# A change to a kernel

A Trainium2 kernel in raw Bass. Each change is traced through the code before it is run; then its result is given, and at the end why.

## The inputs

From the reference program:

~~~python
D_MODEL = 2048
BATCH = 1
SEQ = 256
DEPTH = 2
HEAD_DIM = 128
N_HEADS_A = D_MODEL // HEAD_DIM
N_KV_A = 4
ROT_DIM = HEAD_DIM // 4
IDX_HEADS = 16
IDX_DIM = 64
IDX_ROT = IDX_DIM // 4
TOPK_MAX = 256
N_HEADS_B = D_MODEL // HEAD_DIM
N_KV_B = 4
BLOCK_Q = 128
PLE_DIM = 256
ROPE_THETA = 500000.0
LN_EPS = 1e-5
N_A_LAYERS = DEPTH // 2
N_B_LAYERS = DEPTH - N_A_LAYERS
ALPHA = (2.0 * DEPTH) ** 0.25
BETA = (8.0 * DEPTH) ** -0.25
WIDTH_A = N_HEADS_A * HEAD_DIM
KVW_A = N_KV_A * HEAD_DIM
SPLITS_A = tuple(int(c) for c in np.cumsum([WIDTH_A, KVW_A, KVW_A, WIDTH_A, IDX_HEADS * IDX_DIM, IDX_DIM]))
COLS_A = WIDTH_A + 2 * KVW_A + WIDTH_A + IDX_HEADS * IDX_DIM + IDX_DIM + IDX_HEADS
WIDTH_B = N_HEADS_B * HEAD_DIM
KVW_B = N_KV_B * HEAD_DIM
DEPTH_2 = 1
MIX_WIDTH = D_MODEL
MLA_WIDTH = D_MODEL // 2
HGRN_WIDTH = MIX_WIDTH - MLA_WIDTH
MLA_HEADS = 8
MLA_V_DIM = MLA_WIDTH // MLA_HEADS
MLA_NOPE_DIM = 128
MLA_ROPE_DIM = 64
MLA_Q_RANK = D_MODEL // 4
N_MOD = 6
def setup_inputs(seed=0):
    out = dict(first_inputs(seed))
    for name, value in second_inputs(seed + 1).items():
        if name != "x":
            out[name + "_2"] = value
    return out
def setup_inputs(seed=0):
    import zlib
    import numpy as np
    out = dict(_drawn_inputs(seed))
    spreads = {}
    factors = {'b_mod_2': 3.718,
     'post_mix_g_2': 4.153,
     'pre_mlp_g_2': 4.052,
     'post_mlp_g_2': 4.531,
     'q_norm_g_2': 8.0,
     'kv_norm_g_2': 8.0,
     'hgrn_norm_g_2': 18.612,
     'hgrn_lb_logits_fwd_2': 4.75,
     'hgrn_lb_logits_bwd_2': 4.359}
    for name, (base, spread) in spreads.items():
        noise = np.random.default_rng([zlib.crc32(name.encode()), seed]).standard_normal(out[name].shape)
        drawn = base * np.exp(spread * noise) if base else spread * noise
        out[name] = __import__('jax').numpy.asarray(drawn.astype(out[name].dtype))
    for name, factor in factors.items():
        out[name] = (out[name] * factor).astype(out[name].dtype)
    return out
~~~

## The kernel

This version passes the check below. Parts that the changes do not touch are left out, as marked.

~~~python
from collections import defaultdict, namedtuple
from contextlib import ExitStack
import concourse.bass as bass
from concourse import mybir
F32 = mybir.dt.float32
F32R = mybir.dt.float32r
I32 = mybir.dt.int32
U8 = mybir.dt.uint8
ACT = mybir.ActivationFunctionType
ALU = mybir.AluOpType
AXX = mybir.AxisListType.X
P = 128
RB = 2
T = RB * P
D = 2048
KT = D // P
HD = 128
NH = 16
NKV = 4
GROUP = NH // NKV
# ... lines 21 to 30 left out
HH = 8
# ... lines 32 to 61 left out
MODS_FIRST, MODS_GATE, MODS_MIXER, MODS_LAST = 32, 48, 80, 96
# ... lines 63 to 65 left out
def plan():
    out, v, g, s, m = {}, 0, 0, 0, 0
    for n, (name, units, mods, kq, width) in enumerate(STAGES):
        nxt = STAGES[n + 1][0] if n + 1 < len(STAGES) else None
        q0, t0 = [], []
# ... lines 71 to 82 left out
    at, slots, counts, before = 0, [], [], []
    last, n = [-1] * 4, [0] * 4
    for st in PLAN.values():
# ... lines 86 to 94 left out
    return slots, counts, before, sorted((last[k], k) for k in range(4))
# ... lines 96 to 108 left out
    slots, before, last = [], [], [-1] * (RING + len(SPARE_SLOTS))
    for st in PLAN.values():
# ... lines 111 to 118 left out
def quarter_at(st, u, j):
    return st.q0[u] + j + LEAD[st.mods[u]][j]
# ... lines 121 to 124 left out
def split_tile(m, which, st, u, j, first, last):
    k = slot(st, u, j)
    if k >= RING:
        return m.spare[k - RING][which][:, first:last]
    return (m.hi, m.lo)[which][:, k, first:last]
# ... lines 130 to 134 left out
class Lane:
# ... lines 136 to 138 left out
    def at(self, key="step"):
        return self.base.get(key, 0) + self.n[key]
    def did(self, ins):
        ins.then_inc(self.step, 1)
        self.n["step"] += 1
    def sync(self):
        self.eng.wait_ge(self.step, self.at())
    def link(self, ins):
        self.did(ins)
        self.sync()
    def loop(self, count, per, body, first=0):
# ... lines 150 to 180 left out
def crossed(x, half, flip=False):
# ... lines 182 to 184 left out
    return bass.AP(tensor=x.tensor, offset=x.offset + d, ap=[x.ap[0], [2 * half, x.ap[2][1] // (2 * half)], [plane + half, 2], [1, half]])
# ... lines 186 to 205 left out
def memory(nc, ctx, d, out):
    m = Names()
    def sb(name, shape, dt=F32):
        return ctx.enter_context(nc.sbuf_tensor(name, shape, dt))
    def ps(name, shape):
        return ctx.enter_context(nc.psum_tensor(name, shape, F32))
    def sem(name):
        return ctx.enter_context(nc.semaphore(name))
    arena = nc.alloc_sbuf_tensor("arena", [P, WORDS], F32)
    base = nc.lookup_mloc(arena).addr
    def at(name, word, shape, dt=F32):
# ... lines 217 to 220 left out
        return nc.alloc_sbuf_tensor_at(name, shape, dt, offset=base + 4 * word)
    raw_words = 4 * 4 * 512
    raw_arena = nc.alloc_sbuf_tensor("raw", [P, 4, 2048], F32)
    raw_base = nc.lookup_mloc(raw_arena).addr
    m.raw = raw_arena
    def at_raw(name, word, shape, dt=F32):
        n = 1
        for x in shape[1:]:
            n *= x
# ... lines 230 to 236 stand in the diff
    m.cond = sb("cond_row", [P, D])
    m.spare = [[nc.alloc_sbuf_tensor_at(f"w_{part}_spare_{n}", [P, 2048], F32R, offset=nc.lookup_mloc(m.cond).addr) if word is None
                else at(f"w_{part}_spare_{n}", word, [P, 2048], F32R) for part, word in zip(("high", "low"), words)] for n, words in enumerate(SPARE_SLOTS)]
    m.modc = sb("mod_columns", [P, MOD_TILES])
    m.modr = sb("mod_rows", [64, P])
    m.brow = sb("mod_bias_rows", [64, P])
    m.m_krd = sb("m_k_rope_rows", [P, RB, P])
    m.grow = nc.alloc_sbuf_tensor_at("mod_gain_rows", [64, P], F32, offset=nc.lookup_mloc(m.m_krd).addr)
    m.cs = sb("cos_sin", [P, 2, RB, NROT])
    m.st = sb("stats", [P, RB, 4, 6])
    m.mv = sb("mean_var", [P, 2 * RB, 2])
    m.rstd = sb("rstd", [P, 2 * RB])
    m.msq = sb("mean_square", [P, 2 * RB])
    m.x_sq = sb("x_square_sums", [P, RB, 4])
    m.m_sq = sb("mix_square_sums", [P, RB, 4])
    m.mcol = sb("mlp_norm_columns", [P, 3 * KT])
    m.dummy = sb("credit_word", [P, 1])
# ... lines 254 to 259 left out
    m.x0t = at("x_t", 0, [P, KT, T])
# ... lines 261 to 307 left out
    m.h_kd = nc.alloc_sbuf_tensor_at("h_keys", [P, 2, 4, T], F32, offset=nc.lookup_mloc(m.cond).addr)
# ... lines 309 to 326 left out
    m.h_md = at("h_spans", 18432, [P, 2, 9, P], F32R)
    m.h_mask = at("h_level_masks", 22784, [P, LEVELS - 1, P], U8)
    m.h_ng = at("h_norm_g", 23008, [P, 1])
    m.mix = at("mix", 4096, [P, RB, D])
    m.x_pg = at("x_row_post", 10240, [P, D])
    m.y = at("mlp_sum", 4096, [P, RB, D])
    m.uh = at("u_high", 8192, [P, KT, T], F32R)
    m.ul = at("u_low", 12288, [P, KT, T], F32R)
# ... lines 335 to 342 stand in the diff
    m.res_d = nc.dram_tensor("residual_kept", (T, D), F32).ap()
    m.s_landed = [sem(f"quarter_landed_{j}") for j in range(4)]
    m.s_raw_used = sem("raw_used")
    m.s_w_high = sem("w_high")
    m.s_w_used = sem("w_used")
    m.s_x_high_ready = sem("x_high_ready")
    m.s_x_low_ready = sem("x_low_ready")
    m.s_y_ready = sem("y_ready")
    m.s_const_landed = sem("const_landed")
    m.s_cond_landed = sem("cond_landed")
# ... lines 353 to 356 left out
    m.s_rows2_landed = sem("rows2_landed")
# ... lines 358 to 362 left out
    m.s_cond_ready = sem("cond_ready")
    m.s_mod_turned = sem("mod_turned")
    m.s_mod_row = sem("mod_row")
# ... lines 366 to 458 left out
    m.s_h_a0 = sem("h_own_weights")
    m.s_h_logf = sem("h_logf")
    m.s_h_tr = sem("h_tr")
    m.s_h_qc = sem("h_qc")
    m.s_h_kc = sem("h_kc")
    m.s_h_k1 = sem("h_keys")
    m.s_x_sq = sem("x_squares")
    m.s_mix_added = sem("mix_added")
# ... lines 467 to 472 stand in the diff
    m.s_h_mul = sem("h_mul")
    m.s_h_am = sem("h_am")
    m.s_h_dg = sem("h_dg")
    m.s_h_msk = sem("h_msk")
    m.s_h_off = sem("h_off")
    m.s_h_red = sem("h_red")
    m.s_h_o = sem("h_o")
    m.s_h_oc = sem("h_oc")
    m.s_h_ms1 = sem("h_ms1")
    m.s_h_std = sem("h_std")
    m.s_g_free = [sem(f"product_free_{b}") for b in range(2)]
    m.s_t_full = [sem(f"transposed_full_{b}") for b in range(2)]
    m.s_t_free = [sem(f"transposed_free_{b}") for b in range(2)]
# ... lines 486 to 497 left out
def mod_gains(d, first):
    if first == 0:
        return [(KT, d.pre_mix_g)]
    if first == MODS_FIRST:
        return [(0, d.post_mix_g)]
    return [(0, d.post_mlp_g)]
def rows(ap, n):
    return ap.rearrange("(o n) -> o n", o=1).broadcast_to((P, n))
def scores(m, c):
    w = GROUP * HD
    return m.pb[:, :, 1024 + w * c:1024 + w * c + w], m.b_z11[:, w * c:w * c + w]
# ... lines 509 to 514 stand in the diff
        at = quarter_at(st, u, j)
        if RAW_BEFORE[at] >= 0:
            sp.wait_ge(m.s_raw_used, RAW_BEFORE[at] + 5)
        k = RAW_SLOT[at]
        sp.dma_start(m.raw[:, k, 0:st.kq * st.width], src).then_inc(m.s_landed[k], 16)
    def load_tile(at, src):
        sp.wait_ge(m.s_raw_used, RAW_BEFORE[at] + 5)
        k = RAW_SLOT[at]
        sp.dma_start(m.raw[:, k, :], src).then_inc(m.s_landed[k], 16)
    def load_unit(name, u, after=()):
        st = PLAN[name]
# ... lines 526 to 533 left out
        st = PLAN[name]
# ... lines 535 to 555 left out
    bring(m.cond[:], rows(d.c, D), m.s_cond_landed)
# ... lines 557 to 585 left out
    def c_rows():
        sp.wait_ge(m.s_y_ready, 20)
        sp.wait_ge(m.s_w_used, 4 * PLAN["ple1"].g0 + 8)
# ... lines 589 to 594 left out
    def unit_by_unit(name):
        for u in range(1 if name == "c_f" else 0, PLAN[name].units):
            load_unit(name, u)
            if name == "c_f" and u in (1, 2):
                sp.wait_ge(m.s_w_used, 4 * PLAN["c_f"].g0 + 8)
# ... lines 600 to 602 left out
            if name == "c_f" and u == 3:
                sp.wait_ge(m.s_w_used, 4 * (PLAN["c_f"].g0 + 2) + 4)
# ... lines 605 to 611 left out
    def cond_again():
        sp.wait_ge(m.s_w_used, 4 * (PLAN["mlp"].g0 + 1) + 4 + 2)
# ... lines 614 to 620 left out
    mlp = PLAN["mlp"]
    for u in range(mlp.units):
        load_unit("mlp", u, {(0, 0): x_rows, (2, 3): cond_again})
    sp.wait_ge(m.s_raw_used, RAW_LAST[0][0] + 5)
    sp.wait_ge(m.s_mod_stored, 64)
    bring(m.z_pg[:], rows(m.mod_d[5 * D:6 * D], D), m.s_rows2_landed)
    for rb in range(RB):
# ... lines 628 to 632 left out
    lane = Lane(pool, m.s_pool_step)
# ... lines 634 to 646 left out
def scalar_program(nc, act, m, d):
    lane = Lane(act, m.s_act_step)
    def high(st, u, js=range(4), aside=None):
        n = st.kq * st.width
        for j in js:
            at = quarter_at(st, u, j)
            act.wait_ge(m.s_landed[RAW_SLOT[at]], 16 * RAW_COUNT[at])
            act.wait_ge(m.s_w_used, slot_used(st, u, j))
            act.activation(split_tile(m, 0, st, u, j, 0, n), m.raw[:, RAW_SLOT[at], 0:n], ACT.Copy).then_inc(m.s_w_high, 1)
# ... lines 656 to 659 left out
    def product(st, i, k):
        act.wait_ge(m.s_w_used, 4 * (st.g0 + 2 * i + k) + 8)
        return m.g[:, 2 * k:2 * k + 2, 0:st.width]
    def mod_store(part, first, last):
        act.wait_ge(m.s_mod_row, part)
        act.dma_start(m.mod_d[P * first:P * last].rearrange("(c p) -> c p", p=P), m.modr[0:last - first, :]).then_inc(m.s_mod_stored, 16)
    def mod_bias(first, last):
        act.dma_start(m.brow[0:last - first, :], d.b_mod.rearrange("(c p) -> c p", p=P)[first:last, :]).then_inc(m.s_brow_landed, 16)
        act.wait_ge(m.s_gain_ones, 1)
        for row, gain in mod_gains(d, first):
            act.dma_start(m.grow[row:row + KT, :], gain.rearrange("(c p) -> c p", p=P)).then_inc(m.s_brow_landed, 16)
    def gemm(name, take, next_too=True, late=0, aside=None):
        st = PLAN[name]
# ... lines 673 to 694 left out
    def keep(tile, col, func=ACT.Copy):
        def take(st, i, k):
            src = product(st, i, k)
            act.activation(tile[:, :, bass.ds(col + st.width * (2 * i + k), st.width)], src, func).then_inc(m.s_g_free[k], 1)
# ... lines 699 to 715 left out
    def std(first=0, last=RB):
# ... lines 717 to 727 left out
    for c in range(4):
        act.wait_ge(m.s_xt_landed[c], 16)
        act.activation(m.xh[:, 4 * c:4 * c + 4, :], m.x0t[:, 4 * c:4 * c + 4, :], ACT.Copy).then_inc(m.s_x_high_ready, 1)
        high_unit("a_idx", 0, [c])
    mod_bias(0, MODS_FIRST)
    act.wait_ge(m.s_cond_landed, 16)
    act.activation(m.cond[:], m.cond[:], ACT.Silu).then_inc(m.s_cond_ready, 1)
# ... lines 735 to 739 left out
    def index_aside(b):
        if b == KEYS_AT:
            act.wait_ge(m.s_a_ktp, 1)
            act.activation(m.a_ikt[:], m.u[:, 1, 0:T], ACT.Copy).then_inc(m.s_a_k_copied, 1)
        t = b - DOTS_AT
        if 0 <= t < IDX_PAIRS:
            if t >= 2:
                act.wait_ge(m.s_a_idx_done, t - 1)
            for hh, bank in enumerate((m.t[:, 1, 0:384], m.u[:, 1, 0:384])):
                act.wait_ge(m.s_a_dots, t + 1)
                act.activation(m.a_rl[:, t % 2, hh], bank, ACT.Relu, scale=IDX_D ** -0.5 * IDX_H ** -0.5).then_inc(m.s_a_relu, 1)
        t = b - DOTS_AT + 1
        if 0 <= t < IDX_PAIRS:
            act.wait_ge(m.s_a_iqt, t + 1)
            act.activation(m.a_iqt[:, t % 2], m.t[:, 0, 0:T], ACT.Copy).then_inc(m.s_a_iqc, 1)
# ... lines 755 to 761 left out
    def a_scores_aside(b):
        if b == A_KEYS_AT:
            act.wait_ge(m.s_a_ktp, 2)
            act.activation(m.a_kt[:].rearrange("p (a k) t -> p a (k t)", a=2), m.t[:], ACT.Copy).then_inc(m.s_a_k_copied, 1)
# ... lines 766 to 898 left out
        st = PLAN["ple1"]
# ... lines 900 to 920 left out
    def log_f_high(h):
# ... lines 922 to 926 left out
        act.activation(m.h_lfh[:], lf, ACT.Copy).then_inc(m.s_h_lfh, 1)
    def decays(h, group, dr, banks):
# ... lines 929 to 932 left out
        act.activation(e, banks.rearrange("p b (l t) -> p b l t", l=4), ACT.Exp).then_inc(m.s_h_ex, 1)
    x_banks, y_banks, z_banks = m.g[:, 2:4], m.t, m.u
    def heads_slot(n):
        h, s = divmod(n, 6)
        p = h - 1
        if h < HH and s == 0:
# ... lines 939 to 942 left out
            act.activation(m.h_qt[:], m.u[:, 0, 0:T], ACT.Copy).then_inc(m.s_h_qc, 1)
        if h < HH and s == 1:
            decays(h, 0, 0, x_banks)
        if h < HH and s == 2:
            act.wait_ge(m.s_h_dg, h + 1)
            act.activation(m.h_at[:, h % 2, 0:4:3, :], m.u[:, 0, 0:T].rearrange("p (a t) -> p a t", a=2), ACT.Copy).then_inc(m.s_h_a0, 1)
# ... lines 949 to 955 left out
        if p >= 0 and s == 5:
            bank = m.u[:, 0, 0:T] if p == HH - 1 else m.g[:, 2, 0:T]
            act.wait_ge(m.s_h_o, p + 1)
            act.activation(m.pq[:, :, HD * p:HD * p + HD], bank.rearrange("p (r e) -> p r e", r=RB), ACT.Copy).then_inc(m.s_h_oc, 1)
            for rb in range(RB):
                squares = m.h_kt[:, 1, P * rb:P * rb + P] if p == HH - 1 else m.pf[:, rb, HD * p:HD * p + HD]
                act.activation(squares, bank[:, P * rb:P * rb + P], ACT.Square, accum_out=m.h_ms[:, rb, p:p + 1]).then_inc(m.s_h_sq, 1)
    def by_rows(name, first, tile, func, col, slots, ahead):
        st, done = PLAN[name], first
        for u in range(st.units):
            for j in range(4):
                if j == 3:
                    if func == ACT.Silu:
                        slots(8 * (done + u) + 6)
                    for rb in range(RB):
                        if rb == 0:
                            act.wait_ge(m.s_r_done, done + u + 1)
                        else:
                            act.wait_ge(m.s_w_used, 4 * (st.g0 + u) + 8)
                        act.activation(tile[:, rb, col + st.width * u:col + st.width * (u + 1)], m.g[:, rb, 0:st.width], func).then_inc(m.s_r_free[rb], 1)
# ... lines 976 to 983 left out
        st = PLAN[name]
# ... lines 985 to 998 left out
    def latent_high(q):
        act.wait_ge(m.s_m_pmt, q + 1)
        act.activation(m.xh[:, 2 * q:2 * q + 2, :], latent_banks[q].rearrange("p (k t) -> p k t", k=2), ACT.Copy).then_inc(m.s_m_pmh, 1)
# ... lines 1002 to 1017 left out
    act.activation(m.mq[:].rearrange("p r h e -> p (r h) e")[:, :, NOPE + ROPE:], m.ones[:, 0:ROPE].unsqueeze(1).broadcast_to((P, RB * MH, ROPE)),
                   ACT.Copy, scale=0.0).then_inc(m.s_m_pad, 1)
    high_unit("uq", 0, [3])
    for j in range(4):
        act.wait_ge(m.s_w_used, 4 * uq.g0 + 4 + j + 1)
        act.activation(m.mq[:, :, 2 * j:2 * j + 2, 0:NOPE + ROPE],
                       m.g[:, 2 * (j % 2):2 * (j % 2) + 2, 0:384].rearrange("p r (h e) -> p r h e", h=2), ACT.Copy).then_inc(m.s_g_free[j % 2], 1)
# ... lines 1025 to 1031 left out
    for j in range(4):
        act.wait_ge(m.s_w_used, 4 * ukv.g0 + 4 + j + 1)
        act.activation(m.mkv[:, :, 512 * j:512 * j + 512], m.g[:, 2 * (j % 2):2 * (j % 2) + 2, :], ACT.Copy).then_inc(m.s_g_free[j % 2], 1)
# ... lines 1035 to 1040 left out
    def mla_slot(n):
        if n == 0:
            act.wait_ge(m.s_m_krt_t, 1)
            act.activation(m.m_krt[:], m.u[:, 1, 0:T], ACT.Copy).then_inc(m.s_m_krt_c, 1)
            for c, bank in enumerate((m.t[:, 0], m.t[:, 1], m.u[:, 0], m.u[:, 1])):
                act.wait_ge(m.s_m_ktp, c + 1)
                act.activation(m.m_ktt[:, 2 * c:2 * c + 2, :], bank.rearrange("p (h t) -> p h t", h=2), ACT.Copy).then_inc(m.s_m_ktc, 1)
        h, odd = divmod(n - MLA_FIRST_SLOT, 2)
        if 0 <= h < MH and not odd:
            act.wait_ge(m.s_m_qtp, h + 1)
            act.activation(m.m_qt[:].rearrange("p a t -> p (a t)"), m.t[:, 0, :], ACT.Copy).then_inc(m.s_m_qtc, 1)
        if 0 <= h - 1 < MH and not odd:
            act.wait_ge(m.s_m_ptp, h)
            act.activation(m.m_pt[:].rearrange("p a t -> p (a t)"), m.u[:, 0, :], ACT.Copy).then_inc(m.s_m_ptc, 1)
        if 0 <= h - 2 < MH and not odd:
            act.wait_ge(m.s_m_ogt, h - 1)
            act.activation(m.xh[:, h - 2, :], m.u[:, 1, T:2 * T], ACT.Copy).then_inc(m.s_m_xh, 1)
# ... lines 1058 to 1065 left out
    for b in range(8):
        u, j = divmod(b, 4)
        for rb in range(RB):
            mla_slot(2 * b + rb)
        if b % 2:
            k = (b // 2) % 2
            act.wait_ge(m.s_w_used, 4 * (oh.g0 + u) + 4 + j + 1)
            act.activation(m.mix[:, :, 512 * (b // 2):512 * (b // 2) + 512], m.g[:, 2 * k:2 * k + 2, :], ACT.Copy).then_inc(m.s_g_free[k], 1)
        st, v = (oh, b + 3) if b + 3 < 8 else (om, b - 5)
# ... lines 1075 to 1083 left out
    def mix_squares(rb, c):
        if rb == 0:
            act.wait_ge(m.s_mix_added, c + 1)
        else:
            act.wait_ge(m.s_g_free[c % 2], om.s0 // 2 + 3 + c // 2)
# ... lines 1089 to 1091 left out
        act.activation(thrown, m.mix[:, rb, 512 * c:512 * c + 512], ACT.Square, accum_out=m.m_sq[:, rb, c:c + 1]).then_inc(m.s_mix_sq, 1)
    def row_columns(i):
        rb, c = ROWS_FOUR[i]
# ... lines 1095 to 1104 left out
    def row_squares(rb, chunks=range(4)):
        for c in chunks:
            act.wait_ge(m.s_x_added, 4 * rb + c + 1)
            act.activation(m.mix[:, rb, 512 * c:512 * c + 512], m.res[:, rb, 512 * c:512 * c + 512], ACT.Square, accum_out=m.x_sq[:, rb, c:c + 1]).then_inc(m.s_x_sq, 1)
    mix_squares(0, 0)
    high_unit("mlp", 0, [0])
    mod_bias(MODS_MIXER, MODS_LAST)
# ... lines 1112 to 1135 left out
    mlp = PLAN["mlp"]
    def mlp_high(q, k, js=range(4)):
        high(mlp, 8 * q + k, js)
    def squares(q, k):
        act.wait_ge(m.s_w_used, 4 * (mlp.g0 + 8 * q + k) + 8)
        lane.did(act.activation(m.ur[:, k % 2], m.g[:, 2 * (k % 2):2 * (k % 2) + 2, :], ACT.Relu))
        act.wait_ge(m.s_act_step, lane.at())
        act.activation(m.ur[:, k % 2], m.ur[:, k % 2], ACT.Square).then_inc(m.s_g_free[k % 2], 1)
    def u_high(q, k):
        for half in range(2):
            b = (mlp_t0 + half) % 2
            act.wait_ge(m.s_t_full[b], (mlp_t0 + half) // 2 + 4 * q + k + 1)
# ... lines 1148 to 1175 stand in the diff
def vector_program(nc, dve, m, d):
    lane = Lane(dve, m.s_dve_step)
    stt = dve.scalar_tensor_tensor
    def low(st, u, js=range(4), aside=None):
        n = st.kq * st.width
        for j in js:
            at = quarter_at(st, u, j)
            dve.wait_ge(m.s_w_high, 4 * (st.g0 + u) + j + 1)
            hi, lo = (split_tile(m, which, st, u, j, 0, n) for which in range(2))
            dve.tensor_tensor(lo, m.raw[:, RAW_SLOT[at], 0:n], hi.bitcast(F32), ALU.subtract).then_inc(m.s_raw_used, 1)
            tile = tile_at(st, u, j)
            if tile:
                mod_tile(*tile)
            if aside:
                aside(j)
    def low_unit(name, u, js=range(4), aside=None):
        low(PLAN[name], u, js, aside)
    def mod_tile(tile, at):
        dve.wait_ge(m.s_landed[RAW_SLOT[at]], 16 * RAW_COUNT[at])
        w = m.raw[:, RAW_SLOT[at], :]
        stt(w, w, 1.0, m.cond[:], ALU.mult, ALU.mult, accum_out=m.modc[:, tile:tile + 1]).then_inc(m.s_raw_used, 1)
    def mod_rows(part, first, last):
# ... lines 1198 to 1204 left out
        dve.memset(m.grow[:], 1.0).then_inc(m.s_mod_row, 1)
    def product_done(st, i, k):
        dve.wait_ge(m.s_w_used, 4 * (st.g0 + 2 * i + k) + 8)
    def gemm(name, take=None, next_too=True, late=0, aside=None):
        st = PLAN[name]
        def by(u):
            return aside and (lambda j: aside(4 * u + j + 4 - RING))
# ... lines 1212 to 1231 left out
    def low_columns(k0, uses):
        for q in range(uses):
# ... lines 1234 to 1236 left out
            dve.tensor_tensor(m.xl[:, k, :], m.t[:, n % 2, :].rearrange("p (k t) -> p k t", k=2), m.xh[:, k, :].bitcast(F32), ALU.subtract)\
               .then_inc(m.s_t_free[n % 2], 1)
            lane.n["T"] += 1
            lane.n["xh"] += 1
    def head_columns(k0, uses):
        for q in range(uses):
# ... lines 1243 to 1245 left out
            stt(m.xl[:, k, :], m.t[:, n % 2, :].rearrange("p (k t) -> p k t", k=2), m.h_ng[:], m.xh[:, k, :].bitcast(F32), ALU.mult, ALU.subtract)\
               .then_inc(m.s_t_free[n % 2], 1)
# ... lines 1248 to 1250 left out
        st = PLAN[name]
# ... lines 1252 to 1254 left out
    def rope(x, heads, half, rates, rb, tmp, out=None):
# ... lines 1256 to 1264 left out
    def inverse_std(first=0, last=RB):
# ... lines 1266 to 1268 left out
    def row_low(items, i):
        rb, c = items[i]
# ... lines 1271 to 1273 left out
        dve.tensor_tensor(m.xl[:, k, t], m.t[:, n % 2, :].rearrange("p (k t) -> p k t", k=4), m.xh[:, k, t].bitcast(F32), ALU.subtract)\
           .then_inc(m.s_t_free[n % 2], 1)
# ... lines 1276 to 1278 left out
        for rb in range(RB):
# ... lines 1280 to 1289 left out
    def chunk(c):
        return slice(512 * c, 512 * c + 512)
# ... lines 1292 to 1317 left out
    for c in range(4):
        k = slice(4 * c, 4 * c + 4)
        dve.wait_ge(m.s_x_high_ready, c + 1)
        dve.tensor_tensor(m.xl[:, k, :], m.x0t[:, k, :], m.xh[:, k, :].bitcast(F32), ALU.subtract).then_inc(m.s_x_low_ready, 1)
# ... lines 1322 to 1326 left out
    for rb in range(RB):
# ... lines 1328 to 1337 left out
    dve.wait_ge(m.s_cond_ready, 1)
# ... lines 1339 to 1341 left out
    for rb in range(RB):
# ... lines 1343 to 1349 left out
    blocks = (slice(0, P), slice(P, 384))
# ... lines 1351 to 1376 left out
    for n, (first, heads) in enumerate(((NH, NKV), (0, NH))):
        for rb in range(RB):
# ... lines 1379 to 1381 left out
    def biased(c):
        dve.wait_ge(m.s_a_zc, 4 * (2 * c + 2))
        lg0, lg1 = logits(m, c)
        for lg, first, last in ((lg0, 0, P), (lg1, P, 384)):
# ... lines 1386 to 1388 left out
        dve.tensor_reduce(m.a_nm[:, c, 1], lg1, AXX, ALU.max, negate=True).then_inc(m.s_a_nmax, 1)
# ... lines 1390 to 1393 left out
    def head_low(bank, h):
        xl, xh = (x[:, bass.ds(h, 1), :].rearrange("p k t -> p (k t)") for x in (m.xl, m.xh))
        return dve.tensor_tensor(xl, m.t[:, bank, T:2 * T], xh.bitcast(F32), ALU.subtract)
    def group_low(c, high_ready, done):
        dve.wait_ge(high_ready, c + 1)
        xl, xh = (x[:, GROUP * c:GROUP * c + GROUP, :].rearrange("p (a k) t -> p a (k t)", a=2) for x in (m.xl, m.xh))
        dve.tensor_tensor(xl, m.pairs[c][:, :, :], xh.bitcast(F32), ALU.subtract).then_inc(done, 1)
# ... lines 1401 to 1434 left out
        gemm(name_out, add, late=2)
# ... lines 1436 to 1626 left out
    def decayed(h, group):
        dve.wait_ge(m.s_h_ex, 4 * h + 2 * group + 2)
        for l in range(4):
            half = P >> (4 * group + l)
# ... lines 1631 to 1641 left out
    def heads_slot(n):
# ... lines 1643 to 1654 left out
        if p >= 0 and s == 3:
            banks = m.u if p == HH - 1 else m.t
# ... lines 1657 to 1661 left out
            chosen(p, 6, 3, banks).then_inc(m.s_h_red, 1)
# ... lines 1663 to 1711 left out
    def latent_low(q):
        dve.wait_ge(m.s_m_pmh, q + 1)
        k = slice(2 * q, 2 * q + 2)
        dve.tensor_tensor(m.xl[:, k, :], latent_banks[q].rearrange("p (k t) -> p k t", k=2), m.xh[:, k, :].bitcast(F32), ALU.subtract).then_inc(m.s_m_pml, 1)
# ... lines 1716 to 1738 left out
    for rb in range(RB):
# ... lines 1740 to 1755 left out
    for rb in range(RB):
# ... lines 1757 to 1765 left out
    def mla_slot(n):
# ... lines 1767 to 1781 left out
        if 0 <= h - 2 < MH and not odd:
            c = h - 2
            dve.wait_ge(m.s_m_xh, c + 1)
            dve.tensor_tensor(m.xl[:, c, :], m.u[:, 1, T:2 * T], m.xh[:, c, :].bitcast(F32), ALU.subtract).then_inc(m.s_m_done, 1)
    dve.wait_ge(m.s_mcol_landed, 16)
    lane.link(dve.tensor_tensor(m.mcol[:, 0:2 * KT], m.mcol[:, 0:2 * KT], m.modc[:, MODS_GATE:MODS_MIXER], ALU.add))
    stt(m.mcol[:, KT:2 * KT], m.mcol[:, KT:2 * KT], 1.0, m.mcol[:, 2 * KT:3 * KT], ALU.add, ALU.mult).then_inc(m.s_mcol, 1)
# ... lines 1789 to 1796 left out
    def add_mix(b):
        k = b % 2
        dve.wait_ge(m.s_w_used, 4 * om.g0 + 4 + b + 1)
        x = m.mix[:, :, chunk(b % 4)]
        dve.tensor_tensor(x, x, m.g[:, 2 * k:2 * k + 2, :], ALU.add).then_inc(m.s_g_free[k], 1)
        dve.wait_ge(m.s_g_free[k], (om.s0 + b) // 2 + 2)
    def add_row(c, rb):
# ... lines 1804 to 1807 left out
        else:
            dve.wait_ge(m.s_w_used, 4 * om.g0 + 8 + c + 1)
# ... lines 1810 to 1813 left out
    for k in range(2):
        dve.wait_ge(m.s_g_free[k], om.s0 // 2 + 1)
# ... lines 1816 to 1829 left out
    def first(rb):
        dve.wait_ge(m.s_mix_sq, 4 * rb + 4)
        mean_of(m.m_sq, rb)
    def added(rb, c):
        x = m.res[:, rb, chunk(c)]
        stt(x, m.mix[:, rb, chunk(c)], m.rstd[:, rb:rb + 1], x, ALU.mult, ALU.add).then_inc(m.s_x_added, 1)
# ... lines 1836 to 1838 left out
    def scaled(rb, c):
        dve.tensor_scalar(m.mix[:, rb, chunk(c)], m.res[:, rb, chunk(c)], m.rstd[:, rb:rb + 1], None, ALU.mult).then_inc(m.s_y_ready, 1)
        lane.n["y"] += 1
    def columns_low(i):
        rb, c = ROWS_FOUR[i]
# ... lines 1844 to 1846 left out
        dve.tensor_tensor(m.xl[:, k, t], m.h_cols[:, n % 2, :].rearrange("p (k t) -> p k t", k=4), m.xh[:, k, t].bitcast(F32), ALU.subtract)\
           .then_inc(m.s_t_free[n % 2], 1)
# ... lines 1849 to 1904 left out
    columns_low(6)
    columns_low(7)
    mlp = PLAN["mlp"]
    t0, x0 = lane.n["T"], lane.n["xh"]
    def hidden_low(q, k):
        for half in range(2):
            b = (t0 + half) % 2
            dve.wait_ge(m.s_x_high_ready, x0 + 8 * q + 2 * k + half + 1)
# ... lines 1913 to 1956 stand in the diff
        if rb == 0:
            dve.wait_ge(m.s_first_rows, 4)
        else:
            dve.wait_ge(m.s_w_used, 4 * (mlp.g0 + mlp.units) + 4)
        lane.link(dve.tensor_tensor(y, y, m.g[:, 2 + rb, :], ALU.add))
        lane.link(dve.bn_stats(m.st[:, rb, 3, :], y))
        lane.link(dve.bn_aggr(m.mv[:, rb, :], m.st[:, rb, 0:4, :]))
        row_mean_square(rb)
        lane.did(dve.tensor_tensor(y, y, m.z_pg[:, chunk(3)], ALU.mult))
        inverse_std(rb, rb + 1)
        for c in range(4):
            x = m.res[:, rb, chunk(c)]
            stt(x, m.y[:, rb, chunk(c)], m.rstd[:, rb:rb + 1], x, ALU.mult, ALU.add).then_inc(m.s_mlp_done, 1)
def tensor_program(nc, pe, m, d):
    lane = Lane(pe, m.s_pe_step)
    def quarter(st, u, j, pair, x0, first, last, xh=m.xh, xl=m.xl, middle=None):
        pe.wait_ge(m.s_raw_used, quarter_at(st, u, j) + 5)
        for kk in range(st.kq):
            if middle and kk == st.kq // 2:
                middle()
# ... lines 1977 to 1983 stand in the diff
        ins.then_inc(m.s_w_used, 1)
    def half(st, u, j, bank, rb, x0, first, last, between=None, xh=m.xh, xl=m.xl):
        for kk in range(st.kq):
            if between and kk in between:
                between[kk]()
            hi, lo = (split_tile(m, which, st, u, j, st.width * kk, st.width * kk + st.width) for which in range(2))
            for n, (x, w) in enumerate(((xh, hi), (xh, lo), (xl, hi))):
                ins = pe.matmul(bank[:, 0:st.width], x[:, x0 + kk, P * rb:P * rb + P], w,
                                start=first and kk == 0 and n == 0, stop=last and kk == st.kq - 1 and n == 2)
        return ins
    def unit(st, u, half_s, pair, xh=m.xh, xl=m.xl, aside=None):
        pe.wait_ge(m.s_g_free[pair], half_s + 1)
        for j in range(4):
            quarter(st, u, j, pair, 4 * j, j == 0, j == 3, xh, xl)
            if aside:
                aside(j)
    def row_by_row(between, alone):
        def last(st, u, half_s, pair, aside, xh=m.xh, xl=m.xl):
            pe.wait_ge(m.s_g_free[pair], half_s + 1)
            for j in range(4 - alone):
                quarter(st, u, j, pair, 4 * j, j == 0, False, xh, xl)
                if aside:
                    aside(j)
            for j in range(4 - alone, 4):
                pe.wait_ge(m.s_raw_used, quarter_at(st, u, j) + 5)
                ins = half(st, u, j, m.g[:, 2 * pair], 0, 4 * j, False, j == 3, xh=xh, xl=xl)
                if aside:
                    aside(j)
            ins.then_inc(m.s_first_rows, 1)
            for j in range(4 - alone, 4):
                half(st, u, j, m.g[:, 2 * pair + 1], 1, 4 * j, False, j == 3, between if j == 3 else None, xh=xh, xl=xl).then_inc(m.s_w_used, 1)
        return last
    def gemm(name, after=None, first=None, aside=None, last=None):
        st = PLAN[name]
        def pair(i, first=None):
            for k in range(2):
                if first and k == 0:
                    first(st)
                elif last and 2 * i + k == st.units - 1:
                    last(st, 2 * i + k, st.s0 // 2 + i, k, aside and (lambda j: aside(4 * (2 * i + k) + j)))
                else:
                    unit(st, 2 * i + k, st.s0 // 2 + i, k, aside=aside and (lambda j: aside(4 * (2 * i + k) + j)))
# ... lines 2026 to 2029 left out
    def mod_turn(first, last):
        n = last - first
        pe.transpose(m.u[0:n, 0, 0:P], m.modc[:, first:last], m.ident).then_inc(m.s_mod_turned, 1)
    def bank_for_columns():
        n = lane.n["T"]
        pe.wait_ge(m.s_t_free[n % 2], n // 2 + 1)
        lane.n["T"] += 1
        return n % 2
    def blocks(b, src):
# ... lines 2039 to 2050 left out
    def arriving(x, y_total, per_chunk):
# ... lines 2052 to 2061 left out
        def go(st):
            pe.wait_ge(m.s_g_free[0], st.s0 // 2 + 1)
            for c in range(4):
                for b in range(2):
                    pe.wait_ge(m.s_t_free[b], (n + 2 * c + 2 + 1 - b) // 2 + 1)
# ... lines 2067 to 2077 left out
    def rows_arriving(x, items, turns, first=(0, 2), kept_rows=False):
# ... lines 2079 to 2090 left out
        def go(st):
            if n is None:
                begin()
            if not kept_rows:
                pe.wait_ge(m.s_g_free[0], st.s0 // 2 + 1)
            for i, (rb, c) in enumerate(items):
                if kept_rows and (rb, c) == (1, 0):
                    pe.wait_ge(m.s_g_free[0], st.s0 // 2 + 1)
                pe.wait_ge(m.s_t_free[(n + i) % 2], (n + i) // 2 + 2)
                pe.wait_ge(m.s_raw_used, quarter_at(st, 0, c) + 5)
                between = {at: (lambda nth=nth: turn(nth)) for at, nth in turns[i]} if i in turns else None
                ins = half(st, 0, c, m.g[:, rb], rb, 4 * c, c == 0, c == 3, between)
                if (1 - rb, c) in items[:i]:
                    ins.then_inc(m.s_w_used, 1)
            lane.n["y"] += len(items)
        return {first[0]: begin, first[1]: lambda: turn(1)}, go
    def columns_split():
        n = lane.n["T"]
        for b in range(2):
            pe.wait_ge(m.s_t_free[b], (n + 1 - b) // 2 + 1)
# ... lines 2111 to 2114 left out
    def first_columns(st):
        pe.wait_ge(m.s_g_free[0], st.s0 // 2 + 1)
# ... lines 2117 to 2176 left out
    def probs_transposed(c):
        pe.wait_ge(m.s_a_p, 2 * GROUP * (c + 1))
        lg0, lg1 = logits(m, c)
        for n, (lg, first) in enumerate(((lg0, 0), (lg1, 0), (lg1, P))):
            i = 3 * c + n
            if i < 4:
                pe.wait_ge(m.s_g_free[i // 2], (gate.s0 + gate.units) // 2 + 1)
# ... lines 2184 to 2186 left out
    def attend_group(c, probs, v, ready, split, done):
# ... lines 2188 to 2190 left out
        banks = m.pairs[c]
# ... lines 2192 to 2225 left out
    def norm_and_embed(name_out, name_ple, layer, first, last=None):
# ... lines 2227 to 2275 left out
        first, second = m.b_sp[c], m.b_sp2[c]
# ... lines 2277 to 2336 left out
    def heads_slot(n):
        h, s = divmod(n, 6)
        p = h - 1
        if h < HH and s == 0:
            pe.wait_ge(m.s_h_ex, 4 * h)
            if h == 0:
                pe.wait_ge(m.s_mod_row, 2)
# ... lines 2344 to 2347 left out
        if h < HH and s == 1:
# ... lines 2349 to 2352 left out
            if h == 0:
                pe.wait_ge(m.s_g_free[1], (hq.s0 + hq.units) // 2 + 1)
# ... lines 2355 to 2397 left out
    def by_rows(name, first, slots):
        st = PLAN[name]
        for u in range(st.units):
            for j in range(4):
                pe.wait_ge(m.s_raw_used, quarter_at(st, u, j) + 5)
                for rb in range(RB):
# ... lines 2404 to 2406 left out
                    if rb:
                        ins.then_inc(m.s_w_used, 1)
# ... lines 2409 to 2429 left out
    for rb in range(RB):
# ... lines 2431 to 2437 left out
    for st, x0 in ((uq, 0), (ukv, 4)):
        for j in range(4):
# ... lines 2440 to 2445 left out
            pe.wait_ge(m.s_g_free[j % 2], (st.s0 + j) // 2 + 1)
# ... lines 2447 to 2457 left out
    def mla_slot(n):
        if n == 0:
            pe.wait_ge(m.s_m_ready, 1)
            pe.wait_ge(m.s_m_pad, 1)
            for k in range(2):
                pe.wait_ge(m.s_g_free[k], (ukv.s0 + 4) // 2 + 1)
# ... lines 2464 to 2501 left out
    for b in range(8):
        u, j = divmod(b, 4)
        k = (b // 2) % 2
        if b % 2 == 0:
            pe.wait_ge(m.s_g_free[k], (oh.s0 + b // 2) // 2 + 1)
        pe.wait_ge(m.s_raw_used, quarter_at(oh, u, j) + 5)
        for rb in range(RB):
            ins = half(oh, u, j, m.g[:, 2 * k + rb], rb, 8 + 4 * (b % 2), b % 2 == 0, b % 2 == 1)
            if rb:
                ins.then_inc(m.s_w_used, 1)
# ... lines 2512 to 2514 left out
    for j in range(4):
        k = j % 2
        pe.wait_ge(m.s_g_free[k], (om.s0 + j) // 2 + 1)
        pe.wait_ge(m.s_raw_used, quarter_at(om, 0, j) + 5)
        for rb in range(RB if j < 2 else 1):
            ins = half(om, 0, j, m.g[:, 2 * k + rb], rb, 0, True, j < 2)
            if rb:
                ins.then_inc(m.s_w_used, 1)
# ... lines 2523 to 2526 left out
    for j in range(4):
        pe.wait_ge(m.s_raw_used, quarter_at(om, 1, j) + 5)
        half(om, 1, j, m.g[:, MIX_BANKS[0][j]], 0, 4, j < 2, True).then_inc(m.s_om_rows, 1)
    mlp = PLAN["mlp"]
    t0 = lane.n["T"] + 8
    turn_t, turn_y = lane.n["T"], lane.n["y"]
    def turn(i):
        rb, c = ROWS_FOUR[i]
# ... lines 2535 to 2539 left out
    for j in (2, 3):
        pe.wait_ge(m.s_mix_added, j - 1)
        half(om, 0, j, m.g[:, MIX_BANKS[1][j]], 1, 0, True, False).then_inc(m.s_w_used, 1)
    early = {2: {0: lambda: turn(0), 2: lambda: turn(1)}, 3: {2: lambda: turn(2)}}
    for j in range(4):
        if j < 2:
            pe.wait_ge(m.s_mix_added, 3 + j)
        half(om, 1, j, m.g[:, MIX_BANKS[1][j]], 1, 4, j < 2, True, early.get(j)).then_inc(m.s_w_used, 1)
    def first(st):
        for rb in range(RB):
            for u in range(2):
                pe.wait_ge(m.s_g_free[u], st.s0 // 2 + rb)
                for c in range(4):
                    if u == 0:
                        i = 4 * rb + c
                        pe.wait_ge(m.s_t_free[(turn_t + i) % 2], (turn_t + i) // 2 + 2)
                    if rb == 0:
                        pe.wait_ge(m.s_raw_used, quarter_at(st, u, c) + 5)
                    between = {at: (lambda nth=nth: turn(nth)) for at, nth in TURNS_MLP.get((u, rb, c), ())}
                    ins = half(st, u, c, m.g[:, 2 * u + rb], rb, 4 * c, c == 0, c == 3, between)
                    if rb:
                        ins.then_inc(m.s_w_used, 1)
        lane.n["y"] += len(ROWS_FOUR)
    def hidden_columns(q, k):
        pe.wait_ge(m.s_g_free[k % 2], mlp.s0 // 2 + 4 * q + k // 2 + 2)
        for half in range(2):
# ... lines 2566 to 2596 stand in the diff
    s, t = i[:, None], i[None, :]
    const = np.concatenate([np.eye(P), np.ones((P, P)), np.where(t <= s, 0.0, NEG), np.where(s < t, 0.0, NEG), s >= t, s // KT == 1], axis=1)
    def inverse(base, half):
        return 1.0 / np.float32(base) ** (np.arange(half, dtype=np.float32) / np.float32(half))
    rates = np.tile(np.concatenate([inverse(500000.0, ROT_A), inverse(500000.0, ROT_I), inverse(10000.0, ROT_M)]), (P, 1))
    tau, spans = s, np.zeros((P, 2, 9, P))
    def span(mid, right):
        fwd = np.where(right, (mid <= tau) & (tau <= t), (t < tau) & (tau < mid))
        bwd = np.where(right, (mid <= tau) & (tau < t), (t <= tau) & (tau < mid))
        return fwd, bwd
    def level(l):
        half = P >> l
        return span(t // (2 * half) * (2 * half) + half, t % (2 * half) >= half)
    order = [span(P, np.zeros((1, P), bool))] + [level(l) for l in range(1, 4)]
    order += [span(0, np.ones((1, P), bool))] + [level(l) for l in range(4, LEVELS)]
    for n, pair in enumerate(order):
        for dr in range(2):
            spans[:, dr, n] = pair[dr]
# ... lines 2615 to 2618 left out
def packed(inputs):
    import numpy as np
    def quarters(w, col, units, width):
        k = w.reshape(4, 4, P, w.shape[1])[:, :, :, col:col + units * width].reshape(4, 4, P, units, width)
        return k.transpose(3, 0, 2, 1, 4).reshape(units, 4, P, 4 * width)
    def pieces(w, width):
        k = w.reshape(w.shape[0] // P, P, 4, width).transpose(2, 1, 0, 3)
# ... lines 2626 to 2696 left out
~~~

## The check

Each version is built for the chip and then run in the instruction-level simulator with its race detector on. The run must end, and the outputs must be finite and agree with the reference within bounds. A version can fail by a data race, a semaphore race, a deadlock, NaN or inf, wrong values, a read of memory that it has not written, or a refusal by the build. The simulator fills memory that was never written with NaN and refuses most reads of bytes that still belong to an earlier tile. The race detector takes semaphore waits and drains, with what follows from them, as order. Queue order serves between TensorE's matmuls and transposes, except in the row-tile case below; on another engine it does not order a compute instruction's write after an earlier compute instruction's read, whatever the distance. It also counts as data races, when nothing orders them, two engines on one PSUM bank and 32-partition quadrant, reads included; two matmuls from different row tiles of one tiling mode into one bank and quadrant; and two Pool instructions in which different Q7 cores both read or both write the same 16 partitions, the cores being counted from each operand's start partition. A wait on an engine's compute instruction covers its earlier compute instructions. Most reads of SBUF or PSUM bytes last written under another tensor's name are refused, padding included.

## Change 1, to the kernel above

~~~diff
--- before.py
+++ after.py
@@ -230,7 +230,8 @@
         assert word + n <= raw_words, (name, word + n)
         return nc.alloc_sbuf_tensor_at(name, shape, dt, offset=raw_base + 4 * word)
     m.hi, m.lo = sb("w_high", [P, RING, 2048], F32R), sb("w_low", [P, RING, 2048], F32R)
-    m.xh, m.xl = sb("x_high", [P, KT, T], F32R), sb("x_low", [P, KT, T], F32R)
+    m.xx = sb("x_high_and_low", [P, 2, KT, T], F32R)
+    m.xh, m.xl = m.xx[:, 0], m.xx[:, 1]
     m.const = sb("const", [P, NCONST])
     m.ident, m.ones = m.const[:, C_IDENT:C_IDENT + P], m.const[:, C_ONES:C_ONES + P]
     m.tri, m.late, m.ge = (m.const[:, c:c + P] for c in (C_TRI, C_LATE, C_GE))
@@ -335,8 +336,8 @@
     m.ur = at("u_rows", 16384, [P, 2, RB, 512])
     m.z_pg = at_raw("z_row_post", 2048 * RAW_LAST[0][1], [P, D])
     m.g = ps("products", [P, 4, 512])
-    m.t = ps("transposed", [P, 2, 512])
-    m.u = ps("aside", [P, 2, 512])
+    m.tu = ps("aside", [P, 4, 512])
+    m.t, m.u = m.tu[:, 0:2], m.tu[:, 2:4]
     m.h_cols = m.u
     m.pairs = [m.u, m.t, m.u, m.g[:, 2:4, :]]
     m.mod_d = nc.dram_tensor("mod_row", (6 * D,), F32).ap()
@@ -467,6 +468,10 @@
     m.s_mix_sq = sem("mix_squares_summed")
     m.s_mcol_landed = sem("mlp_columns_landed")
     m.s_mcol = sem("mlp_columns")
+    m.s_up_sum = sem("hidden_columns_summed")
+    m.s_up_high = sem("hidden_columns_high")
+    m.s_up_low = sem("hidden_columns_low")
+    m.s_down_added = sem("mlp_products_added")
     m.s_x_added = sem("x_added")
     m.s_h_d = sem("h_d")
     m.s_h_ex = sem("h_ex")
@@ -509,6 +514,12 @@
 def logits(m, c):
     w = GROUP * HD
     return m.pa[:, 0, w * c:w * c + w].rearrange("p (h t) -> p h t", h=GROUP), m.a_l1[:, GROUP * c:GROUP * c + GROUP, :]
+def hidden_blocks(m, k):
+    return m.ur[:, k % 2].rearrange("p r (a t) -> p (r a) t", a=2)
+def up_banks(m, k):
+    return m.g[:] if k % 2 else m.tu[:]
+def down_banks(m, k):
+    return (m.t, m.u, m.g[:, 0:2], m.g[:, 2:4])[k - 4]
 def sync_program(nc, sp, m, d, out):
     lane = Lane(sp, m.s_pe_step)
     def load_quarter(st, u, j, src):
@@ -1148,28 +1159,42 @@
             act.activation(m.uh[:, 4 * k + 2 * half:4 * k + 2 * half + 2, :], m.t[:, b, :].rearrange("p (k t) -> p k t", k=2), ACT.Copy)\
                .then_inc(m.s_x_high_ready, 1)
     mlp_t0 = lane.n["T"]
+    def first_quarter():
+        for k in range(8):
+            if k == 4:
+                mlp_high(0, 5, [0])
+                u_high(0, 3)
+                mlp_high(0, 5, [1, 2])
+            elif k == 0:
+                mlp_high(0, 2, range(3))
+            elif k > 1:
+                mlp_high(0, k + 1, range(3))
+            if k < 4:
+                squares(0, k)
+            if 1 <= k <= 3:
+                u_high(0, k - 1)
+            if k:
+                mlp_high(0, k + 1, [3])
+            if k == 1:
+                act.wait_ge(m.s_cond_landed, 32)
+                act.activation(m.cond[:], m.cond[:], ACT.Silu).then_inc(m.s_cond_ready, 1)
+    def hidden_squares(q, k):
+        u = m.ur[:, k % 2]
+        act.wait_ge(m.s_up_sum, 4 * (q - 1) + k + 1)
+        lane.link(act.activation(u, u, ACT.Relu))
+        lane.link(act.activation(u, u, ACT.Square))
+        act.activation(m.uh[:, 4 * k:4 * k + 4, :], hidden_blocks(m, k), ACT.Copy).then_inc(m.s_up_high, 1)
     def quarter(q, last):
         for k in range(8):
-            if k == 4:
-                mlp_high(q, 5, [0])
-                u_high(q, 3)
-                mlp_high(q, 5, [1, 2])
-            elif (q, k) == (0, 0):
-                mlp_high(0, 2, range(3))
-            elif (q, k) != (0, 1) and (k < 7 or not last):
+            if k < 7 or not last:
                 mlp_high(q, k + 1, range(3))
+                if last and k == 4:
+                    mod_store(3, MODS_MIXER, MODS_LAST)
+                mlp_high(q, k + 1, [3])
             if k < 4:
-                squares(q, k)
-            if last and k == 4:
-                mod_store(3, MODS_MIXER, MODS_LAST)
-            if 1 <= k <= 3:
-                u_high(q, k - 1)
-            if (q, k) > (0, 0) and (k < 7 or not last):
-                mlp_high(q, k + 1, [3])
-            if (q, k) == (0, 1):
-                act.wait_ge(m.s_cond_landed, 32)
-                act.activation(m.cond[:], m.cond[:], ACT.Silu).then_inc(m.s_cond_ready, 1)
-    for q in range(4):
+                hidden_squares(q, k)
+    first_quarter()
+    for q in range(1, 4):
         quarter(q, q == 3)
     for rb in range(RB):
         std(rb, rb + 1)
@@ -1913,44 +1938,62 @@
             s = slice(4 * k + 2 * half, 4 * k + 2 * half + 2)
             dve.tensor_tensor(m.ul[:, s, :], m.t[:, b, :].rearrange("p (k t) -> p k t", k=2), m.uh[:, s, :].bitcast(F32), ALU.subtract)\
                .then_inc(m.s_t_free[b], 1)
+    def first_quarter():
+        for k in range(8):
+            if k == 2:
+                dve.wait_ge(m.s_cond_ready, 2)
+            if k == 4:
+                low(mlp, 5, [0])
+                hidden_low(0, 3)
+                low(mlp, 5, [1, 2])
+            elif k == 0:
+                low(mlp, 2, range(3))
+            elif k > 1:
+                low(mlp, k + 1, range(3))
+            if 1 <= k <= 3:
+                hidden_low(0, k - 1)
+            if k:
+                low(mlp, k + 1, [3])
+            if k >= 4:
+                dve.wait_ge(m.s_w_used, 4 * (mlp.g0 + k) + 8)
+                dve.tensor_copy(m.y[:, :, chunk(k - 4)], m.g[:, 2 * (k % 2):2 * (k % 2) + 2, :]).then_inc(m.s_g_free[k % 2], 1)
+    def hidden_sum(q, k):
+        banks = up_banks(m, k)
+        dve.wait_ge(m.s_w_used, 4 * (mlp.g0 + 8 * q + k) + 8)
+        dve.tensor_reduce(hidden_blocks(m, k), banks.rearrange("p b (a t) -> p b t a", a=2), AXX, ALU.add).then_inc(m.s_up_sum, 1)
+    def hidden_columns_low(q, k):
+        dve.wait_ge(m.s_up_high, 4 * (q - 1) + k + 1)
+        blocks = slice(4 * k, 4 * k + 4)
+        dve.tensor_tensor(m.ul[:, blocks, :], hidden_blocks(m, k), m.uh[:, blocks, :].bitcast(F32), ALU.subtract).then_inc(m.s_up_low, 1)
     def hidden_quarter(q, last):
         for k in range(8):
-            if (q, k) == (0, 2):
-                dve.wait_ge(m.s_cond_ready, 2)
-            if k == 4:
-                low(mlp, 8 * q + 5, [0])
-                hidden_low(q, 3)
-                low(mlp, 8 * q + 5, [1, 2])
-            elif (q, k) == (0, 0):
-                low(mlp, 2, range(3))
-            elif (q, k) != (0, 1) and (k < 7 or not last):
-                low(mlp, 8 * q + k + 1, range(3))
+            if last and k == 7:
+                dve.wait_ge(m.s_rows2_landed, 48)
+                lane.sync()
+                for c in range(3):
+                    gain_chunk(c)
+                return
+            low(mlp, 8 * q + k + 1, range(3))
+            if k < 4:
+                hidden_sum(q, k)
+            else:
+                dve.wait_ge(m.s_w_used, 4 * (mlp.g0 + 8 * q + k) + 8)
+                y = m.y[:, :, chunk(k - 4)]
+                dve.tensor_tensor(y, y, down_banks(m, k), ALU.add).then_inc(m.s_down_added, 1)
+                if last:
+                    dve.wait_ge(m.s_down_added, 4 * (q - 1) + k - 3)
+                    for rb in range(RB):
+                        lane.did(dve.bn_stats(m.st[:, rb, k - 4, :], m.y[:, rb, chunk(k - 4)]))
+            low(mlp, 8 * q + k + 1, [3])
+            if k < 4:
+                hidden_columns_low(q, k)
             if last and k == 3:
                 mod_rows(3, MODS_MIXER, MODS_LAST)
-            if 1 <= k <= 3:
-                hidden_low(q, k - 1)
-            if (q, k) > (0, 0) and (k < 7 or not last):
-                low(mlp, 8 * q + k + 1, [3])
-            if k >= 4:
-                if last and k == 7:
-                    dve.wait_ge(m.s_rows2_landed, 48)
-                    lane.sync()
-                    for c in range(3):
-                        gain_chunk(c)
-                    return
-                dve.wait_ge(m.s_w_used, 4 * (mlp.g0 + 8 * q + k) + 8)
-                y = m.y[:, :, chunk(k - 4)]
-                products = m.g[:, 2 * (k % 2):2 * (k % 2) + 2, :]
-                ins = dve.tensor_tensor(y, y, products, ALU.add) if q else dve.tensor_copy(y, products)
-                ins.then_inc(m.s_g_free[k % 2], 1)
-                if last:
-                    dve.wait_ge(m.s_g_free[k % 2], mlp.s0 // 2 + 4 * q + k // 2 + 2)
-                    for rb in range(RB):
-                        lane.did(dve.bn_stats(m.st[:, rb, k - 4, :], m.y[:, rb, chunk(k - 4)]))
     def gain_chunk(c):
         y = m.y[:, :, chunk(c)]
         lane.did(dve.tensor_tensor(y, y, m.z_pg[:, chunk(c)].unsqueeze(1).broadcast_to((P, RB, 512)), ALU.mult))
-    for q in range(4):
+    first_quarter()
+    for q in range(1, 4):
         hidden_quarter(q, q == 3)
     for rb in range(RB):
         y = m.y[:, rb, chunk(3)]
@@ -1977,7 +2020,7 @@
             for rb in range(RB):
                 a = slice(P * rb, P * rb + P)
                 hi, lo = (split_tile(m, which, st, u, j, st.width * kk, st.width * kk + st.width) for which in range(2))
-                bank = m.g[:, 2 * pair + rb, 0:st.width]
+                bank = (m.g[:, 2 * pair + rb] if pair < 2 else m.tu[:, 2 * pair - 4 + rb])[:, 0:st.width]
                 for n, (x, w) in enumerate(((xh, hi), (xh, lo), (xl, hi))):
                     ins = pe.matmul(bank, x[:, x0 + kk, a], w,
                                     start=first and kk == 0 and n == 0, stop=last and kk == st.kq - 1 and n == 2)
@@ -2566,31 +2609,61 @@
             b = (t0 + half) % 2
             pe.wait_ge(m.s_t_free[b], (t0 + half) // 2 + 4 * q + k + 1)
             blocks(b, lambda kt, rb: m.ur[:, k % 2, rb, T * half + P * kt:T * half + P * kt + P])
-    def hidden_quarter(q, first=None, last=False):
-        for k in range(8):
+    def first_quarter():
+        first(mlp)
+        hidden_columns(0, 0)
+        for k in range(2, 8):
             xs = (m.xh, m.xl) if k < 4 else (m.uh, m.ul)
-            if first and k == 0:
-                first(mlp)
-            elif first and k == 1:
-                pass
-            elif k == 4:
-                pe.wait_ge(m.s_g_free[0], mlp.s0 // 2 + 4 * q + 3)
+            if k == 4:
+                pe.wait_ge(m.s_g_free[0], mlp.s0 // 2 + 3)
                 for j in range(4):
                     if j == 2:
-                        hidden_columns(q, 3)
+                        hidden_columns(0, 3)
                     for half in range(2):
-                        pe.wait_ge(m.s_t_free[(t0 + half) % 2], (t0 + half) // 2 + 4 * q + j + 2)
-                    quarter(mlp, 8 * q + 4, j, 0, 4 * j, j == 0, j == 3, m.uh, m.ul)
-            elif last and k == 7:
-                row_by_row(None, 2)(mlp, 8 * q + k, mlp.s0 // 2 + 4 * q + k // 2, k % 2, None, *xs)
+                        pe.wait_ge(m.s_t_free[(t0 + half) % 2], (t0 + half) // 2 + j + 2)
+                    quarter(mlp, 4, j, 0, 4 * j, j == 0, j == 3, m.uh, m.ul)
             else:
-                unit(mlp, 8 * q + k, mlp.s0 // 2 + 4 * q + k // 2, k % 2, *xs)
-            if 1 <= k <= 3:
-                hidden_columns(q, k - 1)
-            if last and k == 3:
-                mod_turn(MODS_MIXER, MODS_LAST)
-    for q in range(4):
-        hidden_quarter(q, None if q else first, q == 3)
+                unit(mlp, k, mlp.s0 // 2 + k // 2, k % 2, *xs)
+            if k <= 3:
+                hidden_columns(0, k - 1)
+    def hidden_up(q, k):
+        if k >= 2:
+            pe.wait_ge(m.s_up_sum, 4 * (q - 1) + k - 1)
+        elif q > 1:
+            pe.wait_ge(m.s_down_added, 4 * (q - 2) + 2 * k + 2)
+        elif k == 1:
+            for b in range(2):
+                pe.wait_ge(m.s_g_free[b], mlp.s0 // 2 + 5)
+        banks = up_banks(m, k)
+        for j in range(4):
+            pe.wait_ge(m.s_raw_used, quarter_at(mlp, 8 * q + k, j) + 5)
+            for kk in range(4):
+                x = 4 * j + kk
+                for b in range(4):
+                    hi, lo = (split_tile(m, which, mlp, 8 * q + k, j, 512 * kk + P * b, 512 * kk + P * b + P) for which in range(2))
+                    pe.matmul(banks[:, b, :].rearrange("p (a t) -> p a t", a=2), hi, m.xx[:, :, x, :], start=x == 0, stop=False)
+                    ins = pe.matmul(banks[:, b, 0:T], lo, m.xh[:, x, :], start=False, stop=x == KT - 1)
+            ins.then_inc(m.s_w_used, 1)
+    def hidden_down(q, k, last):
+        pe.wait_ge(m.s_up_sum, 4 * (q - 1) + (3 if k < 6 else 4))
+        if last and k == 5:
+            pe.wait_ge(m.s_mod_row, 3)
+        if last and k == 7:
+            row_by_row(None, 2)(mlp, 8 * q + k, mlp.s0 // 2 + 4, 1, None, m.uh, m.ul)
+            return
+        for j in range(4):
+            if k == 4:
+                pe.wait_ge(m.s_up_low, 4 * (q - 1) + j + 1)
+            quarter(mlp, 8 * q + k, j, (2, 3, 0, 1)[k - 4], 4 * j, j == 0, j == 3, m.uh, m.ul)
+    first_quarter()
+    for q in range(1, 4):
+        for k in range(4):
+            hidden_up(q, k)
+        if q == 3:
+            pe.wait_ge(m.s_up_sum, 4 * (q - 1) + 3)
+            mod_turn(MODS_MIXER, MODS_LAST)
+        for k in range(4, 8):
+            hidden_down(q, k, q == 3)
 def shape_constants():
     import numpy as np
     i = np.arange(P)
~~~

### Trace

1. The hunks, in order.
   - `xh`/`xl` become views of one tensor `xx` [P, 2, KT, T].
   - `t`/`u` become views of one 4-bank PSUM tensor `tu`.
   - Four semaphores are added: `s_up_sum`, `s_up_high`, `s_up_low`, `s_down_added`.
   - Helpers `hidden_blocks`, `up_banks` (odd k: `g`, even k: `tu`) and `down_banks` (t, u, g0:2, g2:4) are added.
   - ACT: `first_quarter` keeps the old path for q=0, and `hidden_squares` serves q=1..3.
   - DVE: the same split, with `hidden_sum` and `hidden_columns_low`; products are added from `down_banks`.
   - PE `quarter`: pairs 2 and 3 select `tu`.
   - PE: `hidden_up` uses weights as the stationary operand, and `hidden_down` follows.

2. Space and views. PSUM was 4+2+2 banks and is now 4+4 = 8 of 8. SBUF does not grow. `m.tu[:, 0:2]` gives [P,2,512], and every printed use slices or rearranges it. Hidden lines might look up the address of `m.xh` or `m.t`; they are left out, so nothing is concluded from them.

3. Is first_quarter the old q=0 path? ACT k=0: high(2, 0..2), squares(0). k=1: squares(1), u_high(0), high(2,[3]), cond Silu. k=4: high(5,[0]), u_high(3), high(5,[1,2]), then [3]. k=7: high(8, all). DVE k=2 waits `s_cond_ready` 2 first, and k≥4 copies to y. PE: first, columns 0, unit 2, columns 1, unit 3, columns 2, then unit 4 with columns 3 inside, then 5..7. All match the removed code at q=0.

4. Arithmetic of `hidden_up`. For x=4j+kk and b=0..3, `hi` is columns 512kk+128b..+128, so the stationary operand is [128,128]. The moving operand `m.xx[:, :, x, :]` is [P,2,256], 512 columns, one full bank of fp32. Half 0 gets hi·xh, half 1 gets hi·xl, and the second matmul adds lo·xh to half 0. Together these are the three old products. Does the start flag hurt? By the Trainium skill's PSUM page a starting matmul clears the bits of its bank and sets those of its columns. The starting one at x=0 covers all 512 columns and precedes lo in TensorE order. Each b has its own bank, so no group clears another. The matmul with `stop` writes only half 0, and that page says the flag has no observable effect on hardware.

5. The reduction. `banks.rearrange("p b (a t) -> p b t a")` over X gives [P,4,256]. `hidden_blocks` views `ur[:, k%2]` as [P,4,256] contiguously. Block 4k+b is hidden column 512k+128b, as the old `T*half + P*kt` placed block 4k+2half+kt. The input is one PSUM tensor and the output is fp32 SBUF, legal on VectorE. Relu, Square and Copy are separated by `lane.link`, so the in-place passes are ordered.

6. `tu` on entry to q=1. Does up(1,0) meet a late reader? It has no wait of its own. PE in unit 4 at j=3 waited `t_free` at +5, while columns 3 had waited +4, so the last free is included. DVE frees after waiting for ACT's high copy. The `h_cols` readers of `u` freed through the same semaphores before hidden_columns(0,0). Closed.

7. `g` on entry. up(1,1) waits both `s_g_free` at mlp.s0//2+5. Unit 0 waited +1, and frees after k=0,2,4,6 give +2..+5; pair 1 is alike. The DVE copies of units 6 and 7 are covered.

8. Later bank turns. up(q,2) waits `up_sum` 4(q-1)+1, the sum of k=0 on `tu`; up(q,3) waits +2, the sum of k=1 on `g`. For q=2: up(2,0) waits `down_added` 2, the adds from t and u; up(2,1) waits 4, both adds from g. q=3: 6 and 8. down 4 and 5 wait +3 (sum 2 off `tu`), down 6 and 7 wait +4 (sum 3 off `g`). Pairs (2,3,0,1) match `down_banks`, and the last unit's pair 1 is `g[:, 2+rb]`, read at the end.

9. `ur` reuse. sum(q,k) writes `ur[k%2]`, which columns_low(q,k-2) read on DVE. What orders a write after that read on one engine? columns_low(k-2) comes before low(k,·) in trip k-1; PE unit k waits on `s_raw_used` from those lows; the sum waits for unit k's `w_used`. The chain closes, and ACT's Copy lies behind `up_high`. At q=1 the old readers are PE transposes, earlier than the awaited matmuls.

10. `uh`/`ul` rewrite. ACT Copy at (q,0) waits `up_sum` 4(q-1)+1, which follows `w_used` of up(q,0), after every down matmul of q-1. DVE's ul write waits `up_high`. down 4 at quarter j waits `up_low` 4(q-1)+j+1, and j reads blocks 4j..4j+3 written by k=j. Units 5..7 follow on PE.

11. y on DVE. add(q,k) rereads what add(q-1,k) wrote. For q=1 the copies raise `g_free`, PE waits in up(1,1), and a later `w_used` returns it. For q=2,3 `down_added` does so through up(q,1). Last quarter: k=4 waits 4·2+4-3 = 9, where 8 adds stood before; k=6 waits 11. bn_stats follows, then `lane.sync()` before the gains at k=7.

12. The modulation turn. At q=3 PE waits `up_sum` 11, so sum(3,2) has left `tu`, then transposes into u bank 0. Its last weight wait is unit 27's, as in the removed placement. down 5, the next writer of that bank, waits `s_mod_row` 3, raised by DVE's `mod_rows`. down 4 uses t, other banks.

13. Cycles. At q=3, DVE trip 3: low(28,0..2), sum(3), low(28,3), columns_low(3) waiting ACT squares(3), then mod_rows. ACT trip 3 issues high(28) first, needing PE slot uses only up to unit 28's first quarter. ACT's mod_store(3) sits in trip 4 after high(29,0..2), and PE unit 28 does not need it. DVE trip k needs `w_used` of unit k, whose lows were issued in trip k-1. No cycle is seen. The last `row_by_row` waits `g_free[1]` s0//2+5, already reached at q=0.

14. Counts. `hidden_up` raises `s_w_used` once per quarter, 4 per unit. The final unit gives 2 from `quarter` and 2 from the second rows. Totals stay 4 per unit, so slot and end waits hold.

15. Weighing. The riskiest access is the DVE reduction rewriting `ur` after its own earlier read, closed by the raw_used/w_used chain of step 9. The bank handovers close by count. The residue is hidden uses of the retyped views. The forecast is a pass.

Verdict before the run: it passes the check (chance of passing: 82 in 100).

### Result

The version passed the check. It also gave the right result on a Trainium2 chip.

## Why change 1 passed

A near version was refused by the build:

~~~text
AssertionError: tensor_tensor: in0 and in1 cannot both be in PSUM; an instruction reads at most one non-scalar input from PSUM (copy one to SBUF first)
  line 202, in _: vector_program(nc, eng, m, d)
  line 1997, in vector_program: hidden_quarter(q, q == 3)
  line 1978, in hidden_quarter: hidden_sum(q, k)
  line 1963, in hidden_sum: dve.tensor_tensor(hidden_blocks(m, k), banks[:, :, 0:T], banks[:, :, T:2 * T], ALU.add).then_inc(m.s_up_sum, 1)
~~~

From that version to this one:

~~~diff
--- before.py
+++ after.py
@@ -518,5 +518,5 @@
     return m.ur[:, k % 2].rearrange("p r (a t) -> p (r a) t", a=2)
 def up_banks(m, k):
-    return m.g if k % 2 else m.tu
+    return m.g[:] if k % 2 else m.tu[:]
 def down_banks(m, k):
     return (m.t, m.u, m.g[:, 0:2], m.g[:, 2:4])[k - 4]
@@ -1961,5 +1961,5 @@
         banks = up_banks(m, k)
         dve.wait_ge(m.s_w_used, 4 * (mlp.g0 + 8 * q + k) + 8)
-        dve.tensor_tensor(hidden_blocks(m, k), banks[:, :, 0:T], banks[:, :, T:2 * T], ALU.add).then_inc(m.s_up_sum, 1)
+        dve.tensor_reduce(hidden_blocks(m, k), banks.rearrange("p b (a t) -> p b t a", a=2), AXX, ALU.add).then_inc(m.s_up_sum, 1)
     def hidden_columns_low(q, k):
         dve.wait_ge(m.s_up_high, 4 * (q - 1) + k + 1)
~~~

The easiest break is the sum of the two halves of each up product. Each bank holds hi·xh plus lo·xh in its first 256 columns and hi·xl in the other 256, so both addends lie in PSUM. The near version added them as `banks[:, :, 0:T]` and `banks[:, :, T:2 * T]` in one `tensor_tensor`. The build refused it: "an instruction reads at most one non-scalar input from PSUM". The Trainium skill's PSUM page gives the same rule for VectorE and adds that on trn2 the second input is read as zeros with no error. Without the refusal the hi·xl term would have been lost (not run).

This version has one input: `dve.tensor_reduce(hidden_blocks(m, k), banks.rearrange("p b (a t) -> p b t a", a=2), AXX, ALU.add)`. The view has shape [128, 4, 256, 2]. X sums its last axis, columns t and 256+t, into the 4 by 256 values of `hidden_blocks`.

The bank handovers are held by counts in the code. `hidden_up` waits `s_up_sum` for k of 2 or 3 and `s_down_added` for k below 2 when q is above 1. At q=1, k=1 it waits both `s_g_free`. `hidden_down` waits for sum 2 or sum 3 before it takes the banks.

The trace in hindsight. The forecast was right. Step 5 decided it: it found a single PSUM input, which is what the near version lacked (its output was the same fp32 tile in SBUF). It did not name the two-input alternative. Steps 6 to 8 close the bank turns: waits of 2 and 4 at q=2, 6 and 8 at q=3, and sums 3 and 4 past 4(q-1), all as recounted. One sentence of step 2 is false: not every printed use of `t` and `u` slices or rearranges it, since `down_banks` returns `m.t` and `m.u` whole to the `tensor_tensor` that adds into y. They are [P, 2, 512] views there, so nothing breaks. Step 13's claim that ACT needs slot uses only up to unit 28's first quarter rests on the value of `RING` and the slot plan, which are left out. Step 2 left open the hidden uses of the retyped views. The pass settles the hidden uses for the simulator, and the chip run gave the right result.

To carry over. When a change leaves two partial sums in PSUM for VectorE to combine, count the non-scalar PSUM inputs of the combining instruction. One `tensor_reduce` over a rearranged view counts as one input, where a `tensor_tensor` of two slices counts as two.
